# A change to a kernel

A Trainium2 kernel in Tile. Each change is traced through the code before it is run; then its result is given, and at the end why.

## The inputs

From the reference program:

~~~python
D_MODEL = 1024
BATCH = 1
SEQ = 128
DEPTH = 2
DEC_BATCH = 1
DEC_SEQ = 512
PAST_LEN = 128
GRID_W = 64
N_HEADS = 8
N_KV_HEADS = 2
HEAD_DIM = 64
GQ = N_HEADS // N_KV_HEADS
ATTN_W = N_HEADS * HEAD_DIM
KV_W = N_KV_HEADS * HEAD_DIM
WINDOW = 128
BLOCK = 128
ROPE_BASE = 10000.0
ROPE_PAIRS = HEAD_DIM // 4
LRU_W = 512
LRU_BLOCKS = 8
LRU_BW = LRU_W // LRU_BLOCKS
LRU_C = 8.0
CONV_W = 4
CONV_LEFT = 2
S5_W = 512
S5_GROUP_CH = 16
S5_GROUPS = S5_W // S5_GROUP_CH
S5_N = 64
D_FF = 2816
N_MOD = 9
RMS_EPS = 1e-6
NEG_INF = -1e30
IN_SPLITS = (ATTN_W, ATTN_W + KV_W, ATTN_W + 2 * KV_W, ATTN_W + 2 * KV_W + LRU_W,
             ATTN_W + 2 * KV_W + 2 * LRU_W, ATTN_W + 2 * KV_W + 2 * LRU_W + S5_W)
IN_COLS = IN_SPLITS[-1] + 3 * D_MODEL
kernel_name = "hybrid_lru_s5_swa_diffusion_step"
F32 = jnp.float32
~~~

The reference program's inputs, by name, type and shape:

~~~text
x_prompt: float32 [1, 128, 1024]
x_sample: float32 [1, 512, 1024]
c: float32 [1, 1024]
cache_k: float32 [1, 2, 128, 2, 64]
cache_v: float32 [1, 2, 128, 2, 64]
state_lru: float32 [1, 2, 2, 512]
state_ssm: float32 [1, 2, 2, 2, 32, 64]
c_ctx: float32 [1024]
w_mod: float32 [2, 1024, 9216]
b_mod: float32 [2, 9216]
g_pre: float32 [2, 3, 1024]
g_post: float32 [2, 3, 1024]
w_ffn_gate: float32 [2, 2, 1024, 2816]
w_ffn_up: float32 [2, 2, 1024, 2816]
w_ffn_down: float32 [2, 2, 2816, 1024]
w_in: float32 [2, 1024, 5376]
w_conv: float32 [2, 4, 512]
b_conv: float32 [2, 512]
w_lru_a: float32 [2, 2, 8, 64, 64]
b_lru_a: float32 [2, 2, 512]
w_lru_x: float32 [2, 2, 8, 64, 64]
b_lru_x: float32 [2, 2, 512]
lru_lambda: float32 [2, 2, 512]
s5_lambda_re: float32 [2, 2, 32, 64]
s5_lambda_im: float32 [2, 2, 32, 64]
s5_log_step: float32 [2, 2, 32]
s5_b_re: float32 [2, 2, 32, 64, 16]
s5_b_im: float32 [2, 2, 32, 64, 16]
s5_c_re: float32 [2, 2, 32, 16, 64]
s5_c_im: float32 [2, 2, 32, 16, 64]
s5_d: float32 [2, 512]
w_glu: float32 [2, 512, 2048]
attn_sink: float32 [2, 8]
w_o_lru: float32 [2, 512, 1024]
w_o_attn: float32 [2, 512, 1024]
w_out: float32 [2, 1024, 1024]
~~~

## The kernel

This version passes the check below. Parts that the changes do not touch are left out, as marked.

~~~python
import math
from contextlib import ExitStack
import numpy as np
import concourse.bass as bass
import concourse.tile as tile
from concourse import mybir
F32 = mybir.dt.float32
F32R = mybir.dt.float32r
BF16 = mybir.dt.bfloat16
AF = mybir.ActivationFunctionType
ALU = mybir.AluOpType
AX = mybir.AxisListType
P = 128
D = 1024
KC = 8
L = 2
# ... lines 17 to 22 left out
TA = 384
TB = 256
EPS = 1e-6
class Builder:
    def __init__(self, ctx, tc, A, O, dbg=None, stop=None):
        self.tc, self.nc, self.A, self.O = tc, tc.nc, A, O
        self.dbg, self.stop = dbg, stop
        pool = lambda name, bufs, space=None: ctx.enter_context(
# ... lines 31 to 35 left out
        self.big = pool("big", 1)
        self.xp = pool("xp", 2)
        self.rawp = pool("rawp", 2)
        self.hlp = pool("hlp", 6)
        self.tmp = pool("tmp", 3)
        self.bg = pool("bg", 2)
        self.sm = pool("sm", 4)
        self.psm = pool("psm", 8, bass.MemoryType.PSUM)
        self.dr = pool("dr", 1, bass.MemoryType.DRAM)
        self.uid = 0
    def nm(self, s):
        self.uid += 1
        return f"{s}_{self.uid}"
    def P_(self, dt=F32, shape=None):
        return self.pp.tile(shape or [P, T], dt, tag="P", name=self.nm("P"))
    def W_(self):
        return self.wp.tile([P, 2560], F32, tag="W", name=self.nm("W"))
    def S_(self, n=1, dt=F32):
        return self.sm.tile([P, n], dt, tag=f"s{n}", name=self.nm("s"))
    def mm(self):
        return self.psm.tile([P, 512], F32, tag="mm", name=self.nm("mm"))
    def tr(self):
        return self.mm()
    def slab(self, src):
        nc = self.nc
        raw = self.rawp.tile([P, 1024], F32, tag="raw", name=self.nm("raw"))
        self.last_slab = nc.sync.dma_start(raw, src)
        out = []
        for i in range(2):
            hi = self.hlp.tile([P, 512], F32R, tag="whi", name=self.nm("whi"))
            lo = self.hlp.tile([P, 512], F32R, tag="wlo", name=self.nm("wlo"))
            r = raw[:, i * 512:(i + 1) * 512]
            nc.scalar.copy(hi, r)
            nc.vector.tensor_tensor(lo, r, hi.bitcast(F32), ALU.subtract)
            out.append((hi, lo))
        return out
    def mm3(self, ps, whi, wlo, ahi, alo, first, last):
        nc = self.nc
        nc.tensor.matmul(ps, whi, ahi, start=first, stop=False)
        nc.tensor.matmul(ps, whi, alo, start=False, stop=False)
        nc.tensor.matmul(ps, wlo, ahi, start=False, stop=last)
    def split(self, hi, lo, src, scale=None):
        nc = self.nc
        if scale is None:
            nc.scalar.copy(hi, src)
            return nc.vector.tensor_tensor(lo, src, hi.bitcast(F32), ALU.subtract)
        else:
            nc.scalar.mul(hi, src, scale)
            nc.vector.scalar_tensor_tensor(out=lo, in0=src, scalar=scale, in1=hi.bitcast(F32),
                                           op0=ALU.mult, op1=ALU.subtract)
    def silu_rows(self):
        nc = self.nc
        rows = []
        w = self.W_()
        for ci, name in enumerate(("c_ctx", "c")):
            hs = []
            for h in range(2):
                r = w[:, (2 * ci + h) * 512:(2 * ci + h + 1) * 512]
                src = self.A[name]
                nc.sync.dma_start(r, src[:, h * 512:(h + 1) * 512].to_broadcast([P, 512]))
                t = self.tmp.tile([P, 512], F32, tag="tmp", name=self.nm("tmp"))
                nc.scalar.activation(t, r, AF.Tanh, scale=0.5)
                nc.vector.tensor_scalar(t, t, 0.5, 0.5, ALU.mult, ALU.add)
                nc.vector.tensor_tensor(r, r, t, ALU.mult)
                hs.append(r)
            rows.append(hs)
        self.srows = rows
    def mod_init(self):
        nc = self.nc
        self.mod = {}
        for l in range(L):
            b = self.cp.tile([P, 72], F32, name=f"bmod{l}")
            nc.sync.dma_start(b, self.A["b_mod"][l])
            gp = self.cp.tile([P, 24], F32, name=f"gpre{l}")
            nc.sync.dma_start(gp, self.A["g_pre"][l])
            gq = self.cp.tile([P, 24], F32, name=f"gpost{l}")
            nc.sync.dma_start(gq, self.A["g_post"][l])
            self.mod[l] = dict(b=b, gpre=gp, gpost=gq,
# ... lines 114 to 119 stand in the diff
        v.tensor_scalar(sc[:, 1], sc[:, 1], 0.5, 0.5, ALU.mult, ALU.add)
# ... lines 121 to 132 stand in the diff
            nc.scalar.activation(junk, x, AF.Square, scale=1.0 / 32.0, accum_out=ss)
            v.tensor_scalar(x, x, self.rstd(ss), None, ALU.mult)
            for q in range(2):
                ps = self.tr()
                for i in range(4):
                    nc.tensor.transpose(ps[:, i * P:(i + 1) * P], x[:, (4 * q + i) * P:(4 * q + i + 1) * P], self.ident)
# ... lines 139 to 145 stand in the diff
            w = self.hp.tile([P, 4, 512], F32, tag="h", name=self.nm("w0"))
            nc.sync.dma_start(w, A["w_mod0"][kc])
# ... lines 148 to 153 stand in the diff
        r = self.tmp.tile([P, 512], F32, tag="tmp", name="r0")
        nc.scalar.copy(r, ps)
        pt = self.tr()
        for i in range(4):
            nc.tensor.transpose(pt[:, i * P:(i + 1) * P], r[:, i * P:(i + 1) * P], self.ident)
# ... lines 159 to 167 left out
        hT = self.new_hT()
        def apply(c0, n):
            def h(kc):
                for c, s0, s1 in ((0, c0, P), (1, max(c0, P), c0 + n)):
                    if s0 < s1:
                        x = xT[kc][:, s0:s1]
                        queue(lambda: v.tensor_scalar(x, x, cols[:, 1, c, kc:kc + 1], cols[:, 0, c, kc:kc + 1], ALU.mult, ALU.add))
                nc.scalar.copy(hT[kc][0][:, cs], xT[kc][:, cs])
            def lo(kc):
                args = hT[kc][1][:, cs], xT[kc][:, cs], hT[kc][0][:, cs].bitcast(F32), ALU.subtract
                if kc in self.FP:
                    self.last_n = nc.gpsimd.tensor_tensor(*args)
                else:
                    queue(lambda: v.tensor_tensor(*args))
            def queue(f):
                with self.tc.issue_after(self.tail.ins):
                    self.tail = f()
            cs = slice(c0, c0 + n)
            for kc in range(KC + 1):
                if kc < KC:
                    h(kc)
                if kc:
                    lo(kc - 1)
        apply(*self.HALF[0])
# ... lines 192 to 195 left out
        self.late = [rest]
# ... lines 197 to 200 left out
        w = self.bg.tile([P, 1024], F32, tag="bg", name=self.nm("wmod"))
# ... lines 202 to 205 left out
                jk = self.sm.tile([P, 512], BF16, tag="junk", name=self.nm("junk"), bufs=1)
# ... lines 207 to 212 left out
    def rows(self, pg, f, pn):
# ... lines 214 to 216 left out
        if pn is not None:
            l, ph = pn
            v.memset(s[:, 0:64], 0.0)
            for c in range(2):
                m = self.mod[l]["m"][c]
                b = [s[:, 32 * c + 8 * i:32 * c + 8 * i + 8] for i in range(3)]
                src = m[:, 3 * ph * 8:3 * ph * 8 + 8]
                for i in range(3):
# ... lines 225 to 228 left out
                    src = b[i + 1] if i < 2 else None
# ... lines 230 to 239 left out
        c0 = 0 if pn else 64
        c1 = 96 if pn else 80
        r0 = 64 if pg else 80
        if pg is None:
            v.memset(s[:, 64:80], 0.0)
        ps = self.tr()
        nc.tensor.transpose(ps[:c1 - c0, :P], s[:, c0:c1], self.ident)
        o = 64 - c0
        g = self.tmp.tile([96, P], F32, tag="tmp", name=self.nm("grow"))
        nc.scalar.copy(g[o:c1 - c0], ps[o:c1 - c0, :P])
# ... lines 250 to 252 left out
        if pn is not None:
            bt = self.sm.tile([64, P], BF16, tag="bt", name=self.nm("bt"), bufs=1)
            nc.scalar.copy(bt, ps[0:64, :P])
            out["B"] = bt
            out["Bcol"] = [self.mod[pn[0]]["m"][c][:, 24 * pn[1]:24 * pn[1] + 8] for c in range(2)]
        for key, r in (("G", 0), ("A", 2)):
            if (key == "G" and pg is None) or (key == "A" and pn is None):
                continue
            w = self.W_()
# ... lines 262 to 264 left out
    def rstd(self, ss, ss2=None):
# ... lines 266 to 271 left out
        rs = self.S_()
        nc.gpsimd.tensor_tensor(rs, ms, self.mhalf, ALU.pow)
        return rs
    def prenorm(self, t, x, R, hT):
        nc, v = self.nc, self.nc.vector
        ci = 0 if t == 0 else 1
        n = self.bg.tile([P, 1024], F32, tag="bg", name=self.nm("n"))
        ss = self.S_()
        nc.scalar.activation(n, x, AF.Square, scale=1.0 / 32.0, accum_out=ss)
        rs = self.rstd(ss)
        v.scalar_tensor_tensor(out=n[:, :512], in0=x[:, :512], scalar=rs, in1=R["A"][ci][0], op0=ALU.mult, op1=ALU.mult)
        nc.scalar.mul(n[:, 512:], x[:, 512:], rs)
        self.last_n = nc.gpsimd.tensor_tensor(n[:, 512:], n[:, 512:], R["A"][ci][1], ALU.mult)
        self.turn(t, n, R, hT)
    def turn(self, t, n, R, hT):
        nc, v = self.nc, self.nc.vector
        ci = 0 if t == 0 else 1
        late = t > 2
        def turn():
            for q in range(2):
                ps = self.tr()
                for i in range(4):
                    kc = 4 * q + i
                    o = ps[:, i * P:(i + 1) * P]
                    if late:
                        nc.tensor.transpose(o, n[:, kc * P:(kc + 1) * P], self.ident)
                        continue
                    b = 32 * ci
                    nc.tensor.matmul(o, n[:, kc * P:(kc + 1) * P], self.ident, start=True, stop=False)
                    nc.tensor.matmul(o, R["B"][b:b + 24], self.sel[b:b + 24, kc:kc + 1].to_broadcast([24, P]), start=False, stop=True)
                hv = ps.rearrange("p (k t) -> p k t", k=4)
                if late:
                    pv, hv = hv, n[:, q * 512:(q + 1) * 512].rearrange("p (k t) -> p k t", k=4)
                    v.tensor_tensor(hv, pv, R["Bcol"][ci][:, 4 * q:4 * q + 4].unsqueeze(2).to_broadcast([P, 4, P]), ALU.add)
                hi, lo = (z[q][:, :, t * P:(t + 1) * P] for z in hT.raw)
                nc.scalar.copy(hi, hv)
                v.tensor_tensor(lo, hv, hi.bitcast(F32), ALU.subtract)
        if t < 3:
            turn()
        else:
            self.late.append(turn)
    def flush(self):
        late, self.late = self.late, []
        for f in late:
            f()
    def new_hT(self):
        class H(list):
            pass
        q = [[self.hp.tile([P, 4, T], F32R, tag="h", name=self.nm("h")) for _ in range(2)] for _ in range(2)]
        h = H((q[0][k // 4][:, k % 4], q[1][k // 4][:, k % 4]) for k in range(KC))
        h.raw = q
        return h
    def load_x(self, t, src):
        x = self.xp.tile([P, 1024], F32, tag="x", name=self.nm("x"))
        with self.tc.issue_after(self.last_slab.ins):
            self.nc.sync.dma_start(x, src)
        return x
    def post_half(self, t, nh, ps, part, R, add):
        nc, v = self.nc, self.nc.vector
        p = part[t][nh]
        g = R["G"][0 if t == 0 else 1][nh]
# ... lines 333 to 336 left out
        nc.scalar.activation(ps if add else p, f, AF.Square, scale=1.0 / 32.0, accum_out=ss)
        v.tensor_tensor(p, f, g, ALU.mult)
        return ss
    def post(self, t, f, ss, R, hT, last):
        nc = self.nc
        x = self.xpre.pop(0) if last else self.load_x(t, self.xsrc[t])
        rs = self.rstd(ss[0], ss[1])
        for h in range(2):
            hs = slice(h * 512, (h + 1) * 512)
            if h == 0 or t < 2 or last:
                nc.vector.scalar_tensor_tensor(out=x[:, hs], in0=f[h], scalar=rs, in1=x[:, hs], op0=ALU.mult, op1=ALU.add)
            else:
                nc.scalar.mul(f[h], f[h], rs)
                nc.gpsimd.tensor_tensor(x[:, hs], f[h], x[:, hs], ALU.add)
            if last:
                dst = self.O["y_prompt"] if t == 0 else self.O["y_sample"][(t - 1) * P:t * P, :]
                (nc.scalar if h else nc.sync).dma_start(dst[:, hs], x[:, hs])
        if not last:
            nc.gpsimd.dma_start(self.xd[t], x)
            self.xsrc[t] = self.xd[t]
            self.prenorm(t, x, R, hT)
    def ffn(self, l, i, hT, ph, nxt, last, first=None):
        nc, A = self.nc, self.A
        part = None
        for ch in range(2):
            hid = []
            for jj in range(JC):
                j = ch * JC + jj
                self.background(2 * j)
                if j == 0 and first:
                    wg, wu = first
                else:
                    wg = self.slab(A["w_gate"][l, i, j])
                    wu = self.slab(A["w_up"][l, i, j])
                hh, hl = self.P_(F32R), self.P_(F32R)
                hid.append((hh, hl))
                for c0, n in ((0, TA), (TA, TB)):
                    pg, pu = self.mm(), self.mm()
                    for ps, w in ((pg, wg), (pu, wu)):
                        for kc in range(KC):
                            whi, wlo = w[kc // 4]
                            cs = slice((kc % 4) * P, (kc % 4 + 1) * P)
                            self.mm3(ps[:, :n], whi[:, cs], wlo[:, cs], hT[kc][0][:, c0:c0 + n], hT[kc][1][:, c0:c0 + n],
                                     kc == 0, kc == KC - 1)
                        if j == 0 and first:
                            self.flush()
                    t = self.tmp.tile([P, 512], F32, tag="tmp", name=self.nm("tmp"))[:, :n]
                    nc.scalar.activation(t, pg[:, :n], AF.Tanh, scale=0.5)
                    nc.vector.scalar_tensor_tensor(out=t, in0=t, scalar=1.0, in1=pg[:, :n], op0=ALU.add, op1=ALU.mult)
                    nc.vector.scalar_tensor_tensor(out=t, in0=t, scalar=0.5, in1=pu[:, :n], op0=ALU.mult, op1=ALU.mult)
                    self.prod = self.split(hh[:, c0:c0 + n], hl[:, c0:c0 + n], t)
                    self.flush()
                self.background(2 * j + 1)
            if ch == 0:
                part = self.new_part()
            else:
                hTn = None if last else self.new_hT()
                sst = [[None, None] for _ in range(NT)]
            it = iter(self.down_halves(l, i, ch))
            for nh in range(2):
                ps = [self.mm() for _ in range(NT)]
                STG = self.STG if (ch == 1 and nh == 1) else 0
                for jj in range(JC - STG):
                    if last and ch == 1 and nh == 0 and jj == 1:
                        w = self.W_()
                        self.xpre = [self.xp.tile([P, 1024], F32, tag="x", name=self.nm("x")) for _ in range(2)] + \
                            [self.bg.tile([P, 1024], F32, tag="bg", name=self.nm("x")) for _ in range(2)] + [w[:, :1024]]
                        for t in range(NT):
                            nc.sync.dma_start(self.xpre[t], self.xsrc[t])
                    if ch == 1 and nh == 0 and jj == 3:
                        R = self.rows((l, ph), 0.5, None if last else nxt)
                    whi, wlo = next(it)
                    for t in range(NT):
                        ts = slice(t * P, (t + 1) * P)
                        self.mm3(ps[t], hid[jj][0][:, ts], hid[jj][1][:, ts], whi, wlo, jj == 0, jj == JC - 1)
                rest = [next(it) for _ in range(STG)]
                for t in range(NT):
                    ts = slice(t * P, (t + 1) * P)
                    for r, (whi, wlo) in enumerate(rest):
                        jj = JC - STG + r
                        self.mm3(ps[t], hid[jj][0][:, ts], hid[jj][1][:, ts], whi, wlo, False, jj == JC - 1)
                    if ch == 0:
                        nc.scalar.copy(part[t][nh], ps[t])
                    else:
                        sst[t][nh] = self.post_half(t, nh, ps[t], part, R, True)
                        if nh == 1:
                            self.post(t, part[t], sst[t], R, hTn, last)
        return None if last else hTn
    def down_halves(self, l, i, ch):
        for s in range(JC):
            for h in self.slab(self.A["w_down"][l, i, ch, s]):
                yield h
    def new_part(self):
        b = self.big.tile([P, 5120], F32, tag="big", name=self.nm("part"))
# ... lines 431 to 437 left out
    def plan(self, s5, j0, mods, first):
        q = {}
        for k, (pre, post) in enumerate(s5):
            for o, f in ((0, pre), (1, post)):
                if f:
                    q.setdefault(2 * (j0 + k) + o, []).append(f)
        n = len(mods)
        free = [j for j in range(first, NJ)]
        for i, f in enumerate(mods):
            j = free[i * len(free) // n]
            f = lambda f=f: self.held(f)
            q.setdefault(2 * j + 1, []).append(f)
        q.setdefault(2 * first + 1, []).insert(0, lambda: self.held(self.silu_rows))
        self.bgq = q
    def cmul(self, ore, oim, ar, ai, br, bi, t1, t2, neg_im=False, eng=None):
# ... lines 453 to 455 left out
        v.tensor_tensor(ore, t1, t2, ALU.subtract)
        v.tensor_tensor(t1, ar, bi, ALU.mult)
        v.tensor_tensor(t2, ai, br, ALU.mult)
        if neg_im:
            v.scalar_tensor_tensor(out=oim, in0=t1, scalar=-1.0, in1=t2, op0=ALU.mult, op1=ALU.subtract)
        else:
            v.tensor_tensor(oim, t1, t2, ALU.add)
    def s5_prep(self, l):
        nc, A = self.nc, self.A
        v = nc.vector
        st = {}
        rec = self.cp.tile([P, 3, 32], F32, name=f"rec{l}")
        self.rec[l] = rec
        B = {}
        def alloc():
            big = self.big.tile([P, 5120], F32, tag="big", name=self.nm("s5p"))
            w1, w2 = self.W_(), self.W_()
            B["c"] = big[:, 0:1024].rearrange("p (r g c) -> p r g c", r=2, g=32)
            B["bb"] = big[:, 1024:2048].rearrange("p (r g c) -> p r g c", r=2, g=32)
            B["sv"] = big[:, 2048:2560].rearrange("p (k g) -> p k g", g=32)
            B["pw"] = big[:, 2560:3136].rearrange("p (r e g) -> p r e g", r=2, e=9)
            B["tA"] = big[:, 3136:3648].rearrange("p (r s g) -> p r s g", r=2, s=8)
            B["tB"] = big[:, 3648:4160].rearrange("p (r s g) -> p r s g", r=2, s=8)
            B["bz"] = big[:, 4160:4416].rearrange("p (r g d c) -> p r g d c", r=2, g=4, d=2)
            sh = lambda x: x.rearrange("p (g s c) -> p g s c", g=4, s=8)
            B["t1"], B["t2"] = sh(big[:, 2048:2560]), sh(w1[:, 1024:1536])
            B["t3"], B["t4"] = sh(big[:, 4416:4928]), sh(w1[:, 1536:2048])
            B["prm"] = w1[:, 0:640].rearrange("p (k g) -> p k g", g=32)
            B["m2"] = w1[:, 0:1024].rearrange("p (g r m) -> p g r m", g=4, r=2)
            B["kt"] = [w1[:, 2048 + 128 * i:2176 + 128 * i] for i in range(2)]
            B["m1"] = [w2[:, i * 1024:(i + 1) * 1024].rearrange("p (g r m) -> p g r m", g=4, r=2) for i in range(2)]
            g16 = lambda x: x.rearrange("p (g c) -> p g c", c=16)
            B["bt"] = [g16(w2[:, i * 512:(i + 1) * 512]) for i in range(2)]
            B["tt"] = [g16(w2[:, (2 + i) * 512:(3 + i) * 512]) for i in range(2)]
            B["cn"] = g16(w2[:, 2048:2560])
            B["k0"] = g16(w1[:, 2304:2432])
# ... lines 492 to 501 stand in the diff
            v.tensor_scalar(lre, lre, -1e-4, None, ALU.min)
            eb = self.econ.to_broadcast([P, 32])
            with self.tc.issue_after(self.last_n.ins) if self.last_n else ExitStack():
                nc.gpsimd.tensor_tensor(step, eb, lst, ALU.pow)
# ... lines 506 to 515 left out
            nc.scalar.activation(co, ab_, AF.Sin, scale=-1.0, bias=self.hpi)
# ... lines 517 to 529 left out
            v.tensor_tensor(cfi, t1, t2, ALU.subtract)
            v.tensor_tensor(cfi, cfi, den, ALU.mult)
            st["cf"] = (cfr, cfi)
# ... lines 533 to 537 left out
            for lo, n, m in ((1, 1, 1), (1, 2, 2), (1, 4, 4)):
                o = lo + m
# ... lines 540 to 546 left out
        def b1():
            bt, tt, bb, pw, c = B["bt"], B["tt"], B["bb"], B["pw"], B["c"]
# ... lines 549 to 580 left out
        def build(i):
            g4 = slice(4 * i, 4 * i + 4)
            sh = [P, 4, 8, 16]
            c, bb, tA, tB, bz, m2, m1 = (B[k] for k in ("c", "bb", "tA", "tB", "bz", "m2", "m1"))
# ... lines 585 to 589 left out
            self.cmul(mv(m1, 0), mv(m1, 1), bc[0], bc[1], tb[0], tb[1], B["t3"], B["t4"], eng=nc.gpsimd)
            self.cmul(mv(m2, 0), mv(m2, 1), cc[0], cc[1], ta[0], ta[1], B["t1"], B["t2"], True)
            v.tensor_copy(bz[0:64, :, :, 0], bb[0:64, :, g4])
            v.tensor_copy(bz[64:128, :, :, 1], bb[64:128, :, g4])
        def finish(i):
            g4 = slice(4 * i, 4 * i + 4)
            bz, m2, kt = B["bz"], B["m2"], B["kt"][i % 2]
            m1 = B["m1"][i % 2]
# ... lines 598 to 603 left out
            nc.scalar.copy(kt, ps[:, :P])
            nc.gpsimd.dma_start(self.ktd[l][i], kt)
            mf = m1.rearrange("p g r m -> p (g r m)")
            for h in range(2):
                ps = self.tr()
                for k in range(4):
                    g, ri = 2 * h + k // 2, k % 2
                    nc.tensor.transpose(ps[:, k * P:(k + 1) * P], m1[:, g, ri], self.ident)
                nc.scalar.copy(mf[:, h * 512:(h + 1) * 512], ps)
            nc.gpsimd.dma_start(self.m1d[l][i], mf)
        def toep():
            for r in range(8):
                nc.sync.dma_start(self.m3d[l][r * 16:(r + 1) * 16],
                                  self.kd[l][:, :, r * 16:r * 16 + P].rearrange("g c x -> c g x"))
        bd = [lambda i=i: build(i) for i in range(8)]
        fn = [lambda i=i: finish(i) for i in range(8)]
        return [(None, a), (None, b1), (None, bd[0])] + \
            [(fn[i], bd[i + 1]) for i in range(7)] + [(fn[7], b2), (None, asm), (None, toep)]
    def gemm_fm(self, w, kcs, act, n, c0):
        ps = self.mm()
        for x, kc in enumerate(kcs):
            whi, wlo = w[x // 4]
            cs = slice((x % 4) * P, (x % 4 + 1) * P)
            self.mm3(ps[:, :n], whi[:, cs], wlo[:, cs], act[kc][0][:, c0:c0 + n], act[kc][1][:, c0:c0 + n],
                     x == 0, x == len(kcs) - 1)
        return ps
    HALF = ((0, TA), (TA, TB))
    STG = 5
    def mixer(self, l, hT):
        nc, A, v = self.nc, self.A, self.nc.vector
        H = []
        side = self.s5_front(l, hT, H)
        qk = self.qkv(l, hT, side)
        att = []
        self.attention(l, qk, att, side)
        for _ in side:
# ... lines 640 to 643 left out
        lru = self.lru(l, hT, lo_out)
        acc = [self.W_().rearrange("p (j t) -> p j t", j=4) for _ in range(2)]
        acc = [acc[j // 4][:, j % 4] for j in range(8)]
        self.dump("att", att)
        self.merge(l, hT, 2, "w_oa", att, acc, [lru, scan])
        for _ in scan:
            pass
        self.dump("lo", lo_out)
        s5o = []
        s5 = self.s5_out(l, H, s5o)
        self.merge(l, hT, 0, "w_ol", lo_out, acc, [s5])
        for _ in s5:
            pass
        merged = self.merge(l, hT, 1, "w_glu", s5o, acc)
        self.dump("mg", merged)
        part = self.new_part()
        hTn = self.new_hT()
        sst = [[None, None] for _ in range(NT)]
        it = (h for s in range(8) for h in self.slab(A["w_out"][l, s]))
        for nh in range(2):
            ps = [self.mm() for _ in range(NT)]
            STG = self.STG if nh else 0
            for kc in range(KC - STG):
                if nh == 0 and kc == 2:
                    R = self.rows((l, 1), 1.0, (l, 2))
                whi, wlo = next(it)
# ... lines 670 to 673 left out
            for t in range(NT):
                ts = slice(t * P, (t + 1) * P)
                for r, (whi, wlo) in enumerate(rest):
                    kc = KC - STG + r
# ... lines 678 to 686 left out
            ut = self.bg.tile([P, 8, 80], F32, tag="bg", name=self.nm("ut"))
# ... lines 688 to 700 left out
        for _ in range(self.US):
# ... lines 702 to 715 left out
    def merge(self, l, hT, br, wname, act, acc, side=()):
        nc, A, v = self.nc, self.A, self.nc.vector
# ... lines 718 to 721 left out
        for j in range(8):
            for x in side:
                next(x, None)
            wg = self.slab(A["w_in_fm"][l, 12 + 8 * br + j])
# ... lines 726 to 730 left out
            for c0, n in self.HALF:
                cs = slice(c0, c0 + n)
                pg = self.gemm_fm(wg, range(KC), hT, n, c0)
# ... lines 734 to 742 left out
                else:
# ... lines 744 to 749 left out
                    stt(tz, tz, 0.5, acc[j][:, cs], ALU.mult, ALU.add)
                    self.split(hl[0][:, cs], hl[1][:, cs], tz, 0.5)
        return out
    def gelu2(self, x, n):
        nc, v = self.nc, self.nc.vector
        t = self.tmp.tile([P, 512], F32, tag="tmp", name=self.nm("tmp"))[:, :n]
        nc.scalar.activation(t, x, AF.Square, scale=math.sqrt(0.044715))
        v.scalar_tensor_tensor(out=t, in0=t, scalar=1.0, in1=x, op0=ALU.add, op1=ALU.mult)
        nc.scalar.activation(t, t, AF.Tanh, scale=math.sqrt(2.0 / math.pi))
        v.scalar_tensor_tensor(out=t, in0=t, scalar=1.0, in1=x, op0=ALU.add, op1=ALU.mult)
        return t
    def lru(self, l, hT, out):
        nc, A, v = self.nc, self.A, self.nc.vector
        lp = self.sm.tile([P, 52], F32, tag="lp", name=self.nm("lp"), bufs=1)
# ... lines 764 to 780 left out
        v.scalar_tensor_tensor(out=sp4, in0=acc, scalar=8.0, in1=w0, op0=ALU.mult, op1=ALU.add)
        v.tensor_scalar(nsp4, sp4, -1.0, None, ALU.mult)
        hb = self.sm.tile([P, 2, 2, 4], F32, tag="hb", name=self.nm("hb"), bufs=1)
        v.tensor_scalar(hb, lv[:, :, 0:2], 0.5, None, ALU.mult)
        q4 = self.W_().rearrange("p (k t) -> p k t", k=4)
# ... lines 786 to 794 stand in the diff
                ps = self.gemm_fm(wx, range(KC), hT, n, c0)
                nc.scalar.copy(xl[:, c0:c0 + n], ps[:, :n])
            self.split(whi, wlo, w)
            v.tensor_scalar(xc, xl, lp[:, 8 + m:9 + m], lp[:, 16 + m:17 + m], ALU.mult, ALU.add)
            for j in (0, 1, 3):
                sh = j - 2
                for a, b in ((0, P), (P, T)):
                    o0, o1 = max(a, a - sh), min(b, b - sh)
                    v.scalar_tensor_tensor(out=xc[:, o0:o1], in0=xl[:, o0 + sh:o1 + sh],
# ... lines 804 to 813 stand in the diff
            st = [(self.P_(), q4[:, 2 + d], self.P_()) for d in range(2)]
# ... lines 815 to 828 stand in the diff
                nc.scalar.activation(w, w, AF.Tanh, scale=sp, bias=sp)
                v.scalar_tensor_tensor(out=ix, in0=ix, scalar=1.0, in1=xc, op0=ALU.add, op1=ALU.mult)
                nc.scalar.activation(sq, a, AF.Square)
                v.scalar_tensor_tensor(out=w, in0=sq, scalar=1.0, in1=w, op0=ALU.add, op1=ALU.mult)
            nc.scalar.activation(q4[:, 2:4], q4[:, 2:4], AF.Sqrt)
            for d, (a, w, ix) in enumerate(st):
# ... lines 835 to 844 left out
            y = st[0][0]
            v.tensor_tensor(y, y, st[1][0], ALU.add)
            sts[m] = y
        def gate(m):
            y = sts.pop(m)
            w = self.slab(A["w_in_fm"][l, 8 + m])
            hl = (self.P_(F32R), self.P_(F32R))
            out.append(hl)
            for c0, n in self.HALF:
                ps = self.gemm_fm(w, range(KC), hT, n, c0)
                t = self.gelu2(ps[:, :n], n)
                v.scalar_tensor_tensor(out=t, in0=t, scalar=0.5, in1=y[:, c0:c0 + n], op0=ALU.mult, op1=ALU.mult)
                self.split(hl[0][:, c0:c0 + n], hl[1][:, c0:c0 + n], t)
# ... lines 858 to 865 left out
    def s5_states(self, l, U):
        nc, A, v = self.nc, self.A, self.nc.vector
        H = self.big.tile([P, 5120], F32, tag="big", name=self.nm("H")).rearrange("p (r g k) -> p r g k", r=2, g=32)
        fin = self.sm.tile([P, 2, 32], F32, tag="fin", name=self.nm("fin"), bufs=1)
        ini = self.sm.tile([P, 2, 32], F32, tag="ini", name=self.nm("ini"), bufs=1)
# ... lines 871 to 873 left out
                m1 = self.bg.tile([P, 4, 2, P], F32, tag="bg", name=self.nm("m1"))
# ... lines 875 to 891 left out
    def s5_scan(self, l, H, fin):
# ... lines 893 to 895 left out
        for q in range(63):
            ns = 2 if q < 15 else 1
            hs = [H[:, :, :, q + 64 * x] for x in range(ns)]
# ... lines 899 to 914 left out
    def s5_out(self, l, H, out):
        nc, A, v = self.nc, self.A, self.nc.vector
# ... lines 917 to 920 left out
            m2 = self.bg.tile([P, 4, 2, P], F32, tag="bg", name=self.nm("m2"))
# ... lines 922 to 949 left out
        ps = self.tr()
# ... lines 951 to 954 left out
        for m in range(4):
# ... lines 956 to 961 left out
            for h in range(2):
                xs = yt[:, h * 320:(h + 1) * 320]
# ... lines 964 to 970 left out
    def qkv(self, l, hT, side):
        nc, A, v = self.nc, self.A, self.nc.vector
# ... lines 973 to 983 left out
        for c0 in (0, 640):
# ... lines 985 to 1005 left out
        for t in range(NT):
# ... lines 1007 to 1010 left out
            for kc in range(KC):
                whi, wlo = wkv[kc // 2]
                cs = slice((kc % 2) * 256, (kc % 2) * 256 + 256)
# ... lines 1014 to 1030 left out
        for kc in range(KC):
            whi, wlo = next(halves)
# ... lines 1033 to 1066 left out
    def attention(self, l, qk, out, side):
        nc, A, v = self.nc, self.A, self.nc.vector
        q, kh, kl, V, cv = qk
        sink = self.sm.tile([P, 2, 8], F32, tag="sink", name=self.nm("sink"), bufs=1)
        nc.gpsimd.dma_start(sink[:, 0], A["attn_sink"][l:l + 1, :].to_broadcast([P, 8]))
        v.tensor_scalar(sink[:, 1], sink[:, 0], -1.0, None, ALU.mult)
        plan = {0: (768, 128, [0], {}),
# ... lines 1074 to 1104 left out
        def turn(t, pts):
            n = plan[t][1]
            pT = []
            for g in range(2):
                ps = self.tr()
                for b in range(n // P):
                    nc.tensor.transpose(ps[:, b * P:(b + 1) * P], pts[g][:, b * P:(b + 1) * P], self.ident)
                pT.append(self.P_(shape=[P, 512]))
                nc.scalar.copy(pT[g][:, :n], ps[:, :n])
            return pT
        def values(pr, t, pT):
            c0, n, vb, mk = plan[t]
            po = self.mm()
# ... lines 1118 to 1122 left out
            if t == 0:
                out.append((self.P_(F32R), self.P_(F32R)))
            ts = slice(t * P, (t + 1) * P)
            self.split(out[pr][0][:, ts], out[pr][1][:, ts], po[:, :P])
# ... lines 1127 to 1129 left out
        for i in range(len(items) + LAG):
# ... lines 1131 to 1134 left out
            if i < len(items):
                pend.append(scores(*items[i]))
# ... lines 1137 to 1142 left out
    def lru_out(self):
        ps = self.tr()
        self.nc.tensor.transpose(ps[:16, :P], self.lfin.rearrange("p l d m -> p (l d m)"), self.ident)
        lf = self.tmp.tile([16, P], F32, tag="tmp", name="lf")
        self.nc.scalar.copy(lf, ps[:16, :P])
        self.nc.gpsimd.dma_start(self.O["new_lru"].rearrange("l d (m p) -> (l d m) p", p=P), lf)
    def run(self):
# ... lines 1150 to 1156 stand in the diff
        nc.vector.memset(self.econ, math.e)
        self.hpi = self.cp.tile([P, 1], F32, name="hpi")
        nc.vector.memset(self.hpi, math.pi / 2)
        self.lfin = self.cp.tile([P, L, 2, 4], F32, name="lfin")
        self.rec = {}
        dr = lambda n, s: self.dr.tile(s, F32, tag=n, name=n)
        self.xd = [dr(f"xd{t}", [P, 1024]) for t in range(NT)]
        self.xsrc = [self.A["x_all"][t] for t in range(NT)]
        self.ud, self.yd = dr("ud", [512, 640]), dr("yd", [512, 640])
        self.kd = [dr(f"kd{l}", [32, 16, 240]) for l in range(L)]
        self.ktd = [dr(f"ktd{l}", [8, P, P]) for l in range(L)]
        self.m3d = [dr(f"m3d{l}", [P, 32, P]) for l in range(L)]
# ... lines 1169 to 1175 stand in the diff
            self.sel = self.cp.tile([64, 8], BF16, name="sel")
            nc.vector.tensor_copy(self.sel, sf[:64])
            idb = self.cp.tile([P, P], BF16, name="identb")
            nc.vector.tensor_copy(idb, self.ident)
            self.identb = idb
            mf = self.bg.tile([P, 2, P], F32, tag="bg", name="maskf")
            nc.sync.dma_start(mf, self.A["mask"])
            self.mask = self.cp.tile([P, 2, P], BF16, name="mask")
# ... lines 1184 to 1190 stand in the diff
            hT = self.mixer(l, hT)
            if self.stop == "mix":
                return
            if l + 1 < L:
                self.plan(self.s5_prep(l + 1), 0, modq(l, range(64, 72)) + modq(l + 1, range(16)), 9)
            else:
                self.plan([(None, self.lru_out)], 3, modq(l, range(64, 72)), 0)
            hT = self.ffn(l, 1, hT, 2, (l + 1, 0), l == L - 1)
HEADS = [0, 4, 1, 5, 2, 6, 3, 7]
def _layout(inp):
    g = {k: np.asarray(v) for k, v in inp.items()}
    c = np.ascontiguousarray
    a = {}
    a["x_all"] = c(np.concatenate([g["x_prompt"].reshape(1, P, D), g["x_sample"].reshape(4, P, D)], 0))
    a["c"] = c(g["c"].reshape(1, D))
    a["c_ctx"] = c(g["c_ctx"].reshape(1, D))
    a["w_mod"] = c(g["w_mod"].reshape(L, D, 72, P).transpose(0, 2, 3, 1))
    a["w_mod0"] = c(g["w_mod"][0, :, :2048].reshape(KC, P, 4, 512))
    a["ccT"] = c(np.stack([g["c_ctx"].reshape(KC, P).T, g["c"].reshape(KC, P).T], 2))
    a["b_mod"] = c(g["b_mod"].reshape(L, 72, P).transpose(0, 2, 1))
    a["g_pre"] = c(g["g_pre"].reshape(L, 24, P).transpose(0, 2, 1))
    a["g_post"] = c(g["g_post"].reshape(L, 24, P).transpose(0, 2, 1))
    for k, n in (("w_gate", "w_ffn_gate"), ("w_up", "w_ffn_up")):
        a[k] = c(g[n].reshape(L, 2, KC, P, NJ, P).transpose(0, 1, 4, 3, 2, 5).reshape(L, 2, NJ, P, 1024))
    w = g["w_ffn_down"].reshape(L, 2, 2, JC, P, 2, 512).transpose(0, 1, 2, 5, 3, 4, 6).reshape(L, 2, 2, JC, 2, P, 512)
    a["w_down"] = c(w.transpose(0, 1, 2, 3, 5, 4, 6).reshape(L, 2, 2, JC, P, 1024))
    w_in = g["w_in"]
    cols = np.concatenate([w_in[:, :, 1792:2304], w_in[:, :, 768:1792], w_in[:, :, 2304:]], 2)
    a["w_in_fm"] = c(cols.reshape(L, KC, P, 36, P).transpose(0, 3, 2, 1, 4).reshape(L, 36, P, 1024))
    wq = w_in[:, :, :512].reshape(L, D, 8, 64)[:, :, HEADS].reshape(L, 4, 2, P, 512).transpose(0, 1, 3, 2, 4)
    wkv = w_in[:, :, 512:768].reshape(L, 2, 4, P, 256).transpose(0, 1, 3, 2, 4)
    a["w_qkv"] = c(np.concatenate([wq.reshape(L, 4, P, 1024), wkv.reshape(L, 2, P, 1024)], 1))
    a["w_glu"] = c(g["w_glu"].reshape(L, 4, P, 2, 8, P).transpose(0, 4, 2, 3, 1, 5).reshape(L, 8, P, 1024))
    o_sl = lambda w: c(w.reshape(L, 4, P, 4, 2, P).transpose(0, 3, 2, 4, 1, 5).reshape(L, 4, P, 1024))
    a["w_ol"] = o_sl(g["w_o_lru"])
    a["w_oa"] = o_sl(g["w_o_attn"].reshape(L, 8, 64, D)[:, HEADS].reshape(L, 512, D))
    a["w_out"] = c(g["w_out"].reshape(L, 4, 2, P, 2, 512).transpose(0, 4, 1, 3, 2, 5).reshape(L, 8, P, 1024))
    fm = lambda x: x.reshape(L, -1, 4, P).transpose(0, 3, 1, 2)
    dirs = np.stack([g["b_lru_a"], g["b_lru_x"], g["lru_lambda"], g["state_lru"][0]], 2)
# ... lines 1230 to 1238 stand in the diff
    b = np.stack([g["s5_b_re"], g["s5_b_im"]], 1)
    a["s5_b"] = c(b.transpose(0, 1, 2, 4, 3, 5).reshape(L, 2, P, 32, 16))
    cc = np.stack([g["s5_c_re"], g["s5_c_im"]], 1)
    a["s5_c"] = c(cc.transpose(0, 2, 5, 1, 3, 4).reshape(L, P, 1024))
    d = np.zeros((L, 4, 32, 8), np.float32)
    d[:, :, :16] = g["s5_d"].reshape(L, 4, 8, 16).transpose(0, 1, 3, 2)
    a["s5_d"] = d.reshape(L, P, 8)
    a["s5_init"] = c(g["state_ssm"][0].transpose(0, 1, 4, 2, 3).reshape(L, P, 2, 32))
    ck = g["cache_k"][0].transpose(0, 3, 2, 1)
    a["cache_kT"] = c(np.concatenate([ck, ck], 1))
    a["cache_v"] = c(g["cache_v"][0].reshape(L, P, P))
    a["attn_sink"] = c(g["attn_sink"][:, HEADS])
    pos = np.arange(512)
    inv = (1.0 / (np.float32(10000.0) ** (np.arange(16, dtype=np.float32) / np.float32(16)))).astype(np.float32)
    ang = np.stack([(pos // 64).astype(np.float32)[:, None] * inv, (pos % 64).astype(np.float32)[:, None] * inv], 1)
    co, si = np.cos(ang), np.sin(ang)
    lay = lambda x: c(x.reshape(4, P, 64).transpose(1, 0, 2).astype(np.float32))
    a["rope_cos"] = lay(np.stack([co, co], 2))
    a["rope_sin"] = lay(np.stack([-si, si], 2))
    i = np.arange(P)
    neg = np.float32(-1e30)
    a["mask"] = c(np.stack([np.where(i[None, :] < i[:, None], neg, np.float32(0)),
                            np.where(i[None, :] > i[:, None], neg, np.float32(0))], 1))
    a["ident"] = np.eye(P, dtype=np.float32)
    a["sel"] = c(np.tile(np.eye(8, dtype=np.float32), (8, 1)))
# ... lines 1264 to 1266 left out
def kernel(**inputs):
# ... lines 1268 to 1271 left out
    A = {k: nc.dram_tensor(k, v.shape, mybir.dt.from_np(v.dtype), kind="ExternalInput").ap() for k, v in arrays.items()}
    O = {k: nc.dram_tensor(k, s, F32, kind="ExternalOutput").ap() for k, s in OUTS.items()}
    with tile.TileContext(nc, schedule_with_timeline_sim=True) as tc:
        with ExitStack() as ctx:
# ... lines 1276 to 1280 left out
~~~

## The check

Each version is built for the chip and then run in the instruction-level simulator with its race detector on. The run must end, and the outputs must be finite and agree with the reference within bounds. A version can fail by a data race, a semaphore race, a deadlock, NaN or inf, wrong values, a read of memory that it has not written, or a refusal by the build. The simulator fills memory that was never written with NaN and refuses most reads of bytes that still belong to an earlier tile. Tile gives a tile its slot at its first write; tiles of one tag take their slots in the order in which the code first writes them, while other ready work may be reordered; a deadlock over slots is found when the kernel is built. The race detector takes semaphore waits and drains, with what follows from them, as order. Queue order serves between TensorE's matmuls and transposes, except in the row-tile case below; on another engine it does not order a compute instruction's write after an earlier compute instruction's read, whatever the distance. It also counts as data races, when nothing orders them, two engines on one PSUM bank and 32-partition quadrant, reads included; two matmuls from different row tiles of one tiling mode into one bank and quadrant; and two Pool instructions in which different Q7 cores both read or both write the same 16 partitions, the cores being counted from each operand's start partition. A wait on an engine's compute instruction covers its earlier compute instructions. Most reads of SBUF or PSUM bytes last written under another tensor's name are refused, padding included.

## Change 1, to the kernel above

~~~diff
--- before.py
+++ after.py
@@ -114,6 +114,16 @@
                                m=[self.cp.tile([P, 72], F32, name=f"mod{l}{c}") for c in range(2)])
     def first_norm(self):
         nc, A, v = self.nc, self.A, self.nc.vector
+        wa = self.W_()
+        junk = wa[:, :1024]
+        xT = [self.P_() for _ in range(KC)]
+        xs = [self.xp.tile([P, 1024], F32, tag="x", name=self.nm("x")) for _ in range(2)] + \
+            [self.bg.tile([P, 1024], F32, tag="bg", name=self.nm("x")) for _ in range(2)] + \
+            [wa[:, 1024:2048]]
+        for t in range(3):
+            nc.sync.dma_start(xs[t], A["x_all"][t])
+            if t == 0:
+                nc.sync.dma_start(self.ident, A["ident"])
         sc = self.sm.tile([P, 2, 8, 2], F32, tag="sc", name="sc", bufs=1)
         nc.sync.dma_start(sc[:, 0], A["ccT"])
         nc.scalar.activation(sc[:, 1], sc[:, 0], AF.Tanh, scale=0.5)
@@ -121,12 +131,6 @@
         v.tensor_tensor(sc[:, 1], sc[:, 1], sc[:, 0], ALU.mult)
         scb = self.tmp.tile([P, 8, 2, 16], F32, tag="tmp", name="scb")
         v.tensor_copy(scb, sc[:, 1].unsqueeze(3).to_broadcast([P, 8, 2, 16]))
-        wa = self.W_()
-        junk = wa[:, :1024]
-        xT = [self.P_() for _ in range(KC)]
-        xs = [self.xp.tile([P, 1024], F32, tag="x", name=self.nm("x")) for _ in range(2)] + \
-            [self.bg.tile([P, 1024], F32, tag="bg", name=self.nm("x")) for _ in range(2)] + \
-            [wa[:, 1024:2048]]
         def take(t):
             x = xs[t]
             ss = self.S_()
@@ -139,7 +143,6 @@
                 for i in range(4):
                     (nc.scalar.copy if i % 2 else v.tensor_copy)(xT[4 * q + i][:, t * P:(t + 1) * P], ps[:, i * P:(i + 1) * P])
         for t in range(3):
-            nc.sync.dma_start(xs[t], A["x_all"][t])
             take(t)
         ps = self.mm()
         for kc in range(KC):
@@ -148,6 +151,7 @@
             for jb in range(4):
                 nc.tensor.matmul(ps[32 * jb:32 * jb + 32], scb[:, kc].rearrange("p c m -> p (c m)"), w[:, jb],
                                  start=kc == 0, stop=kc == KC - 1)
+        self.mod_init()
         first = [self.slab(A[w][0, 0, 0]) for w in ("w_gate", "w_up")]
         for t in range(3, NT):
             nc.sync.dma_start(xs[t], A["x_all"][t])
@@ -492,10 +496,11 @@
         def a():
             alloc()
             prm, pw, sv, c = B["prm"], B["pw"], B["sv"], B["c"]
-            nc.sync.dma_start(prm[:, 0:3], A["s5_prm"][l])
-            for i in range(2):
-                nc.sync.dma_start(B["bt"][i], A["s5_b"][l, i])
-            nc.sync.dma_start(c.rearrange("p r g c -> p (r g c)"), A["s5_c"][l])
+            with self.tc.issue_after(self.last_slab.ins):
+                nc.sync.dma_start(prm[:, 0:3], A["s5_prm"][l])
+                for i in range(2):
+                    nc.sync.dma_start(B["bt"][i], A["s5_b"][l, i])
+                nc.sync.dma_start(c.rearrange("p r g c -> p (r g c)"), A["s5_c"][l])
             lre, lim, lst = prm[:, 0], prm[:, 1], prm[:, 2]
             step, lr, mag, ang, k, r, ab_, co, si = (prm[:, i] for i in range(3, 12))
             abr, abi, den, cfr, cfi, t1, t2, num = (prm[:, i] for i in range(12, 20))
@@ -786,9 +791,12 @@
         sq, xl = q4[:, 0], q4[:, 1]
         wls, sts = {}, {}
         def conv(m):
-            w = self.P_(shape=[P, 2, 2, P])
-            nc.gpsimd.dma_start(w, A["w_lru"][l, m].rearrange("p (h d e) -> p h d e", h=2, d=2))
-            whi, wlo = (self.P_(F32R, [P, 2, 2, P]) for _ in range(2))
+            w = self.P_(shape=[P, 4, P])
+            nc.gpsimd.memset(w, 0.0)
+            for h in range(2):
+                hs = slice(64 * h, 64 * h + 64)
+                nc.gpsimd.dma_start(w[hs, :, hs], A["w_lru"][l, m, h].rearrange("p (x e) -> p x e", x=4))
+            whi, wlo = (self.P_(F32R, [P, 4, P]) for _ in range(2))
             xc = self.bg.tile([P, 1024], F32, tag="bg", name=self.nm("xc"))[:, :T]
             wx = self.slab(A["w_in_fm"][l, 4 + m])
             for c0, n in self.HALF:
@@ -804,10 +812,7 @@
                                            scalar=lp[:, 4 * j + m:4 * j + m + 1], in1=xc[:, o0:o1],
                                            op0=ALU.mult, op1=ALU.add)
             xs = [self.xp.tile([P, 1024], F32R, tag="x", name=self.nm("xs"))[:, :T], self.P_(F32R)]
-            for h in range(2):
-                a, b = (slice(64 * (h ^ i), 64 * (h ^ i) + 64) for i in range(2))
-                nc.scalar.copy(xs[h][a], xc[a])
-                v.tensor_tensor(xs[h][b], xc[a], xs[h][a].bitcast(F32), ALU.subtract)
+            self.split(*xs, xc)
             wls[m] = (whi, wlo), xs, xc
         def scan(m):
             w, xs, xc = wls.pop(m)
@@ -815,14 +820,10 @@
             for c0, n in self.HALF:
                 cs = slice(c0, c0 + n)
                 for d in range(2):
-                    for h in range(2):
+                    for x in range(2):
                         ps = self.mm()[:, :n]
-                        for i in range(2):
-                            nc.tensor.matmul(ps, w[i][:, h, d], xs[h][:, cs], start=i == 0, stop=i == 1)
-                        ho = slice(64 * h, 64 * h + 64)
-                        for x in range(2):
-                            nc.scalar.activation(st[d][1 + x][ho, cs], ps[64 * (x ^ h):64 * (x ^ h) + 64], AF.Tanh, scale=0.5,
-                                                 bias=hb[ho, d, x, m:m + 1])
+                        self.mm3(ps, w[0][:, 2 * d + x], w[1][:, 2 * d + x], xs[0][:, cs], xs[1][:, cs], True, True)
+                        nc.scalar.activation(st[d][1 + x][:, cs], ps, AF.Tanh, scale=0.5, bias=hb[:, d, x, m:m + 1])
             for d, (a, w, ix) in enumerate(st):
                 sp, nsp = sp4[:, d, m:m + 1], nsp4[:, d, m:m + 1]
                 nc.scalar.activation(a, w, AF.Exp, scale=nsp, bias=nsp)
@@ -1150,7 +1151,6 @@
         nc = self.nc
         self.bgq, self.late, self.last_n = {}, [], None
         self.ident = self.cp.tile([P, P], F32, name="ident")
-        nc.sync.dma_start(self.ident, self.A["ident"])
         self.mhalf = self.cp.tile([P, 1], F32, name="mhalf")
         nc.vector.memset(self.mhalf, -0.5)
         self.econ = self.cp.tile([P, 1], F32, name="econ")
@@ -1169,7 +1169,6 @@
         self.m1d = [dr(f"m1d{l}", [8, P, 1024]) for l in range(L)]
         self.m2d = [dr(f"m2d{l}", [8, P, 1024]) for l in range(L)]
         with self.tc.manual_schedule(engines={nc.sync.engine}):
-            self.mod_init()
             hT, first = self.first_norm()
             sf = self.S_(8)
             nc.sync.dma_start(sf[:64], self.A["sel"])
@@ -1184,7 +1183,7 @@
             nc.vector.tensor_copy(self.mask, mf)
         for l in range(L):
             modq = lambda ll, cols: [lambda c=c: self.mod_tile(ll, c, self.srows) for c in cols]
-            self.plan(self.s5_prep(0) if l == 0 else [], 0, modq(l, range(16, 64)), 0 if l else 3)
+            self.plan(self.s5_prep(0) if l == 0 else [], 2, modq(l, range(16, 64)), 0 if l else 2)
             hT = self.ffn(l, 0, hT, 0, (l, 1), self.stop == "ffn0", first if l == 0 else None)
             if self.stop == "ffn0":
                 return
@@ -1230,9 +1229,7 @@
     a["lru_prm"] = c(np.concatenate([fm(g["w_conv"]).reshape(L, P, 16), fm(g["b_conv"]).reshape(L, P, 4),
                                      fm(dirs).reshape(L, P, 32)], 2))
     wl = np.stack([g["w_lru_a"], g["w_lru_x"]], 2).reshape(L, 2, 2, 4, 2, 64, 64)
-    wl = wl.transpose(0, 3, 5, 4, 1, 2, 6)
-    wl = np.stack([wl[:, :, :, 0], wl[:, :, :, 1, :, ::-1]], 3).reshape(L, 4, 64, 512)
-    a["w_lru"] = c(np.concatenate([wl, wl], 2))
+    a["w_lru"] = c(wl.transpose(0, 3, 4, 5, 1, 2, 6).reshape(L, 4, 2, 64, 256))
     rows = lambda x: x.transpose(0, 1, 3, 2).reshape(L, P, 32)
     a["s5_prm"] = c(np.stack([rows(g["s5_lambda_re"]), rows(g["s5_lambda_im"]),
                               rows(np.repeat(g["s5_log_step"][..., None], 64, -1))], 2))
~~~

### Trace

1. Hunks in order.
 - first_norm head: `wa`, `xT` and `xs` move up (tags W, P, x, bg). DMAs of `xs[0..2]` and `ident` now go first on the sync queue.
 - first_norm middle: the per-`t` DMA is dropped from the take loop.
 - After the 32-column matmuls: `self.mod_init()` is called there.
 - s5_prep `a()`: four sync DMAs go inside `issue_after(self.last_slab.ins)`.
 - lru conv: `w` becomes `[P, 4, P]`, with a Pool memset plus two DMAs; `xs` is made by `split`.
 - lru scan: one `mm3` and one activation per (d, x).
 - run: the `ident` DMA and `mod_init` are removed.
 - plan for l = 0: `j0` goes 0 to 2 and `first` goes 3 to 2; for l = 1, `j0` 2 with an empty s5 list and `first` 0.
 - _layout: `w_lru` becomes `[L, 4, 2, 64, 256]`.

2. Is `ident` written before its first read? Its only early readers are the transposes in `take(t)`. The DMA at `if t == 0: nc.sync.dma_start(self.ident, A["ident"])` precedes them in code, and it is a tracked dependency. Closed. The `xs` tiles have their first writes in the order x, x, bg as before; `xs[3]` and `xs[4]` are still loaded in `for t in range(3, NT)`. `wa` is first written by `junk` in `take(0)`.

3. Does anything read `self.mod` before the moved `mod_init`? Everything from the top of first_norm through the matmuls is printed: `sc`, `scb`, `take`, `w_mod0`. None of it touches `self.mod`. Lines 159 to 167 come later and are left out. Closed on the printed lines.

4. `issue_after(self.last_slab.ins)` in `a()`: `last_slab` is set by `first = [self.slab(...)]` well before any background slot. The edge points back to an earlier instruction on the same sync engine, so it adds no forward edge.

5. lru layout. The stack gives axes l, d, x, m, h, k, e. `transpose(0, 3, 4, 5, 1, 2, 6)` gives l, m, h, k, d, x, e, reshaped to 256 = (d, x, e). `A["w_lru"][l, m, h]` is [64, 256], viewed as [64, 4, 64]. The destination `w[hs, :, hs]` is partitions 64h.., four matrices, columns 64h... So matrix 2d+x is block diagonal, and `w[0][:, 2 * d + x]` matches. Off-diagonal blocks are zero from the memset; both DMAs overlap it and Tile orders them behind it. The two DMAs are disjoint in partitions.

6. lru arithmetic. `split(*xs, xc)` gives hi to `xs[0]` and lo to `xs[1]`, all [P, 640]. `mm3` with first and last True issues start, middle, stop into one bank of n = 384 or 256 columns, giving whi·xhi + whi·xlo + wlo·xhi. The output partition is 64h+e, and the bias `hb[:, d, x, m:m+1]` lies on the same partitions. The destination `st[d][1 + x][:, cs]` is [P, n]. The P-tag count is unchanged: w, whi, wlo, xs[1], four for `st`. Operands are legal: Pool writes SBUF, and ScalarE reads PSUM.

7. The plan for l = 0. `s5_prep` returns a, b1, bd0 (k = 0, 1, 2), seven pairs (fn[i], bd[i+1]) (k = 3..9), (fn7, b2) (k = 10), asm (k = 11), toep (k = 12). `pre` lands in slot 2(j0+k) and `post` in 2(j0+k)+1. NJ·128 = 2816 gives NJ = 22, and the `w_down` reshape `(L, 2, 2, JC, P, 2, 512)` gives JC = 11, so ch 0 covers j = 0..10.
 - With j0 = 0: a in slot 1, bd7 in slot 19, fn7 in 20, b2 in 21. Slot 21 is `background(2*j + 1)` at j = 10, the very last of ch 0.
 - With j0 = 2: a in slot 5 (j = 2), bd6 in slot 21 (j = 10), fn6 in slot 22 (j = 11), bd7 in 23, fn7 in 24 (j = 12), b2 in 25, asm in 27, toep in 29. Every slot stays below 44, so all run.

8. Do the mods have their rows? `silu_rows` is inserted at index 0 of slot 5, ahead of `a` and of mod 0 (j = free[0] = 2). The last mod is free[47*20//48] = free[19] = 21, before `rows` in ch 1. Order closed.

9. Which buffers cross the ch 0 / ch 1 border now? `alloc()` takes `self.big.tile([P, 5120], F32, tag="big", ...)`, and `self.big = pool("big", 1)` has one slot. `new_part()` takes the same tag, and its call follows ch 0's gate loop: `if ch == 0: part = self.new_part()`. Its first printed write in the ch 0 down phase is `nc.scalar.copy(part[t][nh], ps[t])`. That write needs the slot, so it needs every accessor of s5p to be finished.

10. Among the accessors of s5p after that point: fn6 in slot 22 reads `bz = B["bz"]`, a view `big[:, 4160:4416]`. bd7 in slot 23 reads `c, bb, tA, tB` and writes `bz` and `t1`, among others. All lie in s5p and come in code after the part copies. Under j0 = 0 the last build and finish ended by slot 20, before them.

11. Can the scheduler run fn6 and bd7 ahead of the part copy? `finish` calls `self.tr()`, a tile of tag mm, whose tiles are first written in code order with eight slots. Ahead of it stand the ch 0 down tiles: five for nh = 0, then five for nh = 1. Five plus five exceeds eight. The nh = 0 banks are released only by the copies into `part`, which wait for s5p. So at least two of the nh = 1 tiles never get a slot, and fn6's mm tile, later in the tag's order, gets none either. fn6 therefore cannot finish with `bz`, and s5p is never released. The cycle is part copy → release of s5p → fn6 → mm slot → nh = 1 tile → part copy. No reordering opens it.

12. W tag: silu w, w1 and w2 are live together as before, and `wa` is dead after the j = 0 flush. The wp count is left out; this is not needed for the finding.

13. Weighing: the lru rewrite, the layout and the startup reorder trace clean. The shift of `j0` moves the last uses of the single "big" tile past the first write of `part`, which is certain on every schedule and should be met while the build assigns slots. The forecast is a deadlock over slots.

Verdict before the run: it deadlocks (chance of passing: 3 in 100).

### Result

The version deadlocked.

~~~text
DeadlockException: Deadlock detected!
Tile sink_3828_22801 (needed by I-22802, InstDMACopy from kernel.py::1072) is waiting for a slot of tag 'sink' of pool 'sm' (bufs=1); all of that tag's slots are held by sink_1084_6370.
Tile ini_3890_23148 (needed by I-23149, InstDMACopy from kernel.py::872) is waiting for a slot of tag 'ini' of pool 'sm' (bufs=1); all of that tag's slots are held by ini_1146_6717.
Tile lp_4079_24038 (needed by I-24039, InstDMACopy from kernel.py::769) is waiting for a slot of tag 'lp' of pool 'sm' (bufs=1); all of that tag's slots are held by lp_1335_7607.
Tile part_410_2524 (needed by I-2755, InstTensorCopy from kernel.py::423) is waiting for a slot of tag 'big' of pool 'big' (bufs=1); all of that tag's slots are held by s5p_113_842.
Tile raw_471_2940 (needed by I-2941, InstDMACopy from kernel.py::62) is waiting for a slot of tag 'raw' of pool 'rawp' (bufs=2); all of that tag's slots are held by raw_461_2860, raw_466_2900.
Tile whi_464_2866 (needed by I-2868, InstTensorCopy from kernel.py::68) is waiting for a slot of tag 'whi' of pool 'hlp' (bufs=6); all of that tag's slots are held by whi_444_2736, whi_452_2782, whi_454_2786, whi_457_2822, whi_459_2826, whi_462_2862.
Tile mm_449_2763 (needed by I-2774, InstMatmult from kernel.py::74) is waiting for a slot of tag 'mm' of pool 'psm' (bufs=8); all of that tag's slots are held by mm_411_2525, mm_412_2526, mm_413_2527, mm_414_2528, mm_415_2529, mm_446_2760, mm_447_2761, mm_448_2762.
If the tiles on a line above must be live at the same time, raise bufs= for their tag or give some of them another tag.
  line 1271, in kernel: with tile.TileContext(nc, schedule_with_timeline_sim=True) as tc:
~~~

## Trying a fix

Steps 7 and 9 to 11 found this: `part_410_2524` waits at line 423 for the one `big` slot, held by `s5p_113_842`, while `mm_449_2763` waits behind eight held banks. The first preparation must again start at `j0` 0, ending in slot 21, before the part copies.

~~~diff
--- before.py
+++ after.py
@@ -1184,5 +1184,5 @@
         for l in range(L):
             modq = lambda ll, cols: [lambda c=c: self.mod_tile(ll, c, self.srows) for c in cols]
-            self.plan(self.s5_prep(0) if l == 0 else [], 2, modq(l, range(16, 64)), 0 if l else 2)
+            self.plan(self.s5_prep(0) if l == 0 else [], 0, modq(l, range(16, 64)), 0 if l else 2)
             hT = self.ffn(l, 0, hT, 0, (l, 1), self.stop == "ffn0", first if l == 0 else None)
             if self.stop == "ffn0":
~~~

With `j0` 0 the last build falls in slot 19, `fn7` in 20 and `b2` in 21, all before the first write of `part`. `a` comes after the flush of j = 0, so `wa` is free as before. The earlier `silu_rows` in slot 5 adds no W tile beyond the three live before. The rewritten lru block and the moved loads have not run yet and could hide a second fault, but their layout, slots and order trace clean. Chance of passing: 88 in 100.

The patched version passed the check.

The run confirms that `j0` = 0 clears the deadlock, and the patched version passes, though not run on a chip. It cures the fault for the check and gives up the later start of the first preparation; `first` = 2 stays. "ending in slot 21" is false: `asm` falls in slot 23 and `toep` in 25. That `wa` is free after the flush rests partly on left-out lines. No hunk was tested alone.

## Why change 1 failed

The stated check gives the rule: a tile takes its slot at its first write, and tiles of one tag are first written in code order. The work still due on s5p included fn6 and fn7, which need mm slots that only the waiting copies into `part` release, so reordering could not help. Before the change, the plan line's `j0` = 0 protected these lines: it kept every build and finish in ch 0's gate loop.

On a chip. The build stops while the instructions are being ordered, so no program exists and nothing reaches a chip.

The trace in hindsight. The forecast was right. Steps 9 to 11 decided it, on the slots of step 7, and they hold. Step 2 calls the transposes in `take(t)` the only early readers of `ident`, but `nc.tensor.transpose(pt[:, i * P:(i + 1) * P], r[:, i * P:(i + 1) * P], self.ident)` in `first_norm` reads it too. That read also comes after the DMA, so the conclusion holds. In step 10 the read of `bz` by fn6 rests on left-out lines, though its binding and bd7's writes are printed. Step 3 says that everything through the matmuls is printed, but `take(t)` calls `self.rstd(ss)`, and lines 266 to 271 in `rstd` are left out. Lines 159 to 167 come after the moved `mod_init`, so they leave nothing open there. Step 12 leaves the "W" count open. The failing build stopped before the lru rewrite was run; the patched version keeps that rewrite and passes the check, values and races included.

To carry over. When a change shifts background work by some trips, recompute the slot of each piece and check that the last use of a tile from a one-slot tag still precedes, in code, the first write of the next tile of that tag. If it does not, check whether the later work needs anything that comes only after that write, such as its data or another tag's slots that it releases.
